# A change to a kernel

A Trainium2 kernel in raw Bass. Each change is traced through the code before it is run; then its result is given, and at the end why.

## The inputs

From the reference program:

~~~python
D_MODEL = 1024
BATCH = 1
SEQ = 256
DEPTH = 1
CTX_LEN = 256
GRID_W = 64
D_RNN = 1024
RNN_HEADS = 4
RNN_HEAD_DIM = D_RNN // RNN_HEADS
CONV_W = 4
LRU_C = 8.0
D_POOL = 1024
POOL_WINDOWS = (2, 4, 8, 16)
POOL_GROUP = D_POOL // len(POOL_WINDOWS)
IN_COLS = 2 * D_RNN + D_POOL + 2 * D_MODEL
N_EXPERTS = 32
TOP_K = 4
D_FF = 1024
SWIGLU_LIMIT = 7.0
SWIGLU_ALPHA = 1.702
EPS = 1e-6
kernel_name = 'hybrid_rglru_pool_moe_block'
_drawn_inputs = setup_inputs
def setup_inputs(seed: int = 0) -> dict:
    key = jax.random.key(seed)
    ks = iter(jax.random.split(key, 40))
    f32 = jnp.float32
    L = DEPTH
    def nrm(shape, scale):
        return jax.random.normal(next(ks), shape, f32) * scale
    def gain(shape):
        return 1.0 + 0.05 * jax.random.normal(next(ks), shape, f32)
    u = jax.random.uniform(next(ks), (L, 2, D_RNN), f32, minval=0.9, maxval=0.999)
    a0 = u ** (1.0 / LRU_C)
    lam = jnp.log(a0) - jnp.log1p(-a0)
    return {
        'x': nrm((BATCH, SEQ, D_MODEL), 1.0),
        'c': nrm((BATCH, D_MODEL), 1.0),
        'ctx': nrm((BATCH, CTX_LEN, D_MODEL), 1.0),
        'c_ctx': nrm((D_MODEL,), 1.0),
        'w_mod': nrm((L, D_MODEL, 6 * D_MODEL), 0.5 * D_MODEL ** -0.5),
        'b_mod': nrm((L, 6 * D_MODEL), 0.02),
        'norm_pre_mix': gain((L, D_MODEL)),
        'norm_post_mix': gain((L, D_MODEL)),
        'norm_pre_ffn': gain((L, D_MODEL)),
        'norm_post_ffn': gain((L, D_MODEL)),
        'w_in': nrm((L, D_MODEL, IN_COLS), D_MODEL ** -0.5),
        'conv_w': nrm((L, CONV_W, D_RNN), CONV_W ** -0.5),
        'conv_b': nrm((L, D_RNN), 0.02),
        'lru_wa': nrm((L, 2, RNN_HEADS, RNN_HEAD_DIM, RNN_HEAD_DIM), RNN_HEAD_DIM ** -0.5),
        'lru_ba': nrm((L, 2, D_RNN), 0.02),
        'lru_wx': nrm((L, 2, RNN_HEADS, RNN_HEAD_DIM, RNN_HEAD_DIM), RNN_HEAD_DIM ** -0.5),
        'lru_bx': nrm((L, 2, D_RNN), 0.02),
        'lru_lambda': lam,
        'pool_w': nrm((L, len(POOL_WINDOWS), POOL_GROUP, POOL_GROUP), POOL_GROUP ** -0.5),
        'pool_scale': 1.0 + 0.1 * jax.random.normal(next(ks), (L, D_POOL), f32),
        'w_rnn_proj': nrm((L, D_RNN, D_MODEL), D_RNN ** -0.5),
        'w_pool_proj': nrm((L, D_POOL, D_MODEL), D_POOL ** -0.5),
        'w_out': nrm((L, D_MODEL, D_MODEL), D_MODEL ** -0.5),
        'router_w': nrm((L, D_MODEL, N_EXPERTS), D_MODEL ** -0.5),
        'router_b': nrm((L, N_EXPERTS), 0.01),
        'exp_w1': nrm((L, N_EXPERTS, D_MODEL, 2 * D_FF), D_MODEL ** -0.5),
        'exp_b1': nrm((L, N_EXPERTS, 2 * D_FF), 0.02),
        'exp_w2': nrm((L, N_EXPERTS, D_FF, D_MODEL), D_FF ** -0.5),
        'exp_b2': nrm((L, N_EXPERTS, D_MODEL), 0.02),
    }
def setup_inputs(seed=0):
    import zlib
    import numpy as np
    out = dict(_drawn_inputs(seed))
    spreads = {}
    factors = {'norm_post_ffn': 4.13, 'lru_ba': 8.0, 'lru_bx': 8.0, 'exp_b1': 8.0, 'exp_b2': 8.0}
    for name, (base, spread) in spreads.items():
        noise = np.random.default_rng([zlib.crc32(name.encode()), seed]).standard_normal(out[name].shape)
        drawn = base * np.exp(spread * noise) if base else spread * noise
        out[name] = __import__('jax').numpy.asarray(drawn.astype(out[name].dtype))
    for name, factor in factors.items():
        out[name] = (out[name] * factor).astype(out[name].dtype)
    return out
~~~

## The kernel

This version passes the check below. Parts that the changes do not touch are left out, as marked.

~~~python
from contextlib import ExitStack
import numpy as np
# ... lines 3 to 9 stand in the diff
ACT = mybir.ActivationFunctionType
AX = mybir.AxisListType
ds = bass.ds
P = 128
D = 1024
KT = D // P
SEQ = 256
CTX = 256
TOK = CTX + SEQ
TT = SEQ // P
# ... lines 20 to 25 left out
E = 32
TOPK = 4
SLOTS = 64
MORE = 16
ITEMS = E + MORE
EPS = 1e-6
LIMIT = 7.0
ALPHA = 1.702
CHUNK = 256
CW = KT * CHUNK
RING = 4
# ... lines 37 to 48 stand in the diff
COL = {}
# ... lines 50 to 54 left out
NVEC = P + 64
# ... lines 56 to 62 stand in the diff
        plan += [("lru", s, None), ("xp", s, "A") if s < 4 else ("gg", s - 4, "A")]
    plan += [("mr", c, "A") for c in range(4)] + [("mp", c, "A") for c in range(4)]
# ... lines 65 to 72 left out
def build(nc, I, out):
    ctx = ExitStack()
    with ctx:
        def sb(name, shape, dt=F32):
# ... lines 77 to 88 stand in the diff
        m1 = sb("m1", [P, 2048])
        m2 = sb("m2", [P, 2048])
        psum = [ctx.enter_context(nc.psum_tensor(f"bank{b}", [P, BANK], F32)) for b in range(8)]
        ident = sb("ident", [P, P])
# ... lines 93 to 102 left out
        modT = sb("modT", [P, 32])
        sT = sb("sT", [P, 2 * KT])
# ... lines 105 to 113 stand in the diff
        tabR = sb("tabR", [1, ITEMS], I32)
        more = sb("more", [1, 1], I32)
# ... lines 116 to 127 left out
        vtok = m1[:, :].rearrange("p (t d) -> p t d", t=TT)
# ... lines 129 to 142 left out
        def tmp(n):
            a = 16384 + n * 1024
# ... lines 145 to 163 stand in the diff
        ixf = RB[:, 80:96].rearrange("p (t k) -> p t k", t=TT)
# ... lines 165 to 174 left out
        exc = RB[0:MORE, 1248:1280]
        look = RB[0:MORE, 192:384].rearrange("p (q n) -> p q n", q=2)
# ... lines 177 to 204 stand in the diff
        read_act, read_dve = sem("read_act"), sem("read_dve")
        ssq_ready, rstd_var, rstd_root, tok_scaled = sem("ssq_ready"), sem("rstd_var"), sem("rstd_root"), sem("tok_scaled")
        silu_th, silu_ready = sem("silu_th"), sem("silu_ready")
        lam_abs, lam_exp, lru_consts = sem("lam_abs"), sem("lam_exp"), sem("lru_consts")
# ... lines 209 to 211 left out
        gelu_ready, yrnn_ready, pool_ready = sem("gelu_ready"), sem("yrnn_ready"), sem("pool_ready")
        merged_ready = sem("merged_ready")
        ssq2_ready, var2, root2, x1_ready, v_ready, ssq3_ready, var3, root3 = (
            sem(n) for n in ("ssq2_ready", "var2", "root2", "x1_ready", "v_ready", "ssq3_ready", "var3", "root3"))
# ... lines 216 to 225 stand in the diff
        plan = front_plan()
        number, reads = {}, {"A": 0, "V": 0}
        read_at = []
        for kind, n, reader in plan:
# ... lines 230 to 242 left out
        for kind, n, _ in plan:
# ... lines 244 to 268 left out
        def chunk_used(n):
# ... lines 270 to 272 left out
            if kind in ("xr", "pw"):
# ... lines 274 to 290 stand in the diff
                while len(src.shape) > 1:
# ... lines 292 to 295 left out
                eng.dma_start(vstage[c - o:c - o + n, o:o + P], src).then_inc(vecs_landed, 16)
        def xrows(src):
            return src.broadcast_to([P, src.shape[-1]])
# ... lines 299 to 306 stand in the diff
                    sp.wait_ge(*chunk_used(n - RING))
                for src, o in parts:
                    r = (n % RING) * CW + o
                    w = int(np.prod(src.shape)) // P
                    dst = ring[:, r:r + w]
                    if len(src.shape) == 4:
                        dst = dst.rearrange("p (g k n) -> p g k n", g=src.shape[1], k=src.shape[2])
                    else:
                        dst = dst.rearrange("p (k n) -> p k n", k=src.shape[1])
                    sp.dma_start(dst, src).then_inc(ring_landed[n % RING], 16)
                if n == chunk_no["mp", 0]:
                    sp.wait_ge(lru_done, 2 * HEADS)
                    for r, g in enumerate(ROW_GROUP):
                        sp.dma_start(rows[:, r, :], xrows(I["b_mod"][0:1, g * D:(g + 1) * D])).then_inc(brow_landed, 16)
                    for r, name in enumerate(("norm_post_mix", "norm_pre_ffn", "norm_post_ffn")):
                        sp.dma_start(nrow[:, r, :], xrows(I[name])).then_inc(nrow_landed, 16)
# ... lines 323 to 341 stand in the diff
            sp.wait_ge(out_written, 16 * TT)
        @block.gpsimd
        def _(pool):
# ... lines 345 to 355 left out
            g.affine_select(out=upper[:, :], in_=upper[:, :], compare_op=ALU.is_gt, fill=0.0, base=0,
                            pattern=[[1, P]], channel_multiplier=-1).then_inc(consts_ready, 1)
# ... lines 358 to 364 stand in the diff
            g.memset(xz[:, :, 0:PAD], 0.0)
# ... lines 366 to 393 left out
            for gi in range(4):
# ... lines 395 to 413 left out
                g.tensor_tensor(xs, a[:, :, 8:72], xs, ALU.subtract).then_inc(pool_ready, 1)
                pool.wait_ge(pool_ready, gi + 1)
# ... lines 416 to 432 stand in the diff
            job = [0]
# ... lines 434 to 439 left out
            def end_job(ins):
                job[0] += 1
                ins.then_inc(job_done, 1)
# ... lines 443 to 448 left out
            for kind, n, _ in plan:
# ... lines 450 to 465 left out
                if kind == "xr" and n == 0:
                    pe.wait_ge(read_act, read_at[number["xt", KT - 2]][1])
                    pe.wait_ge(read_dve, read_at[number["xt", KT - 1]][1])
                if kind == "mod" and n == 0:
                    pe.wait_ge(silu_ready, 1)
                b = start_job()
# ... lines 472 to 482 stand in the diff
                        last = mm(b[0:2, 0:CHUNK], sT[:, 2 * k:2 * k + 2], w[:, k, :], start=(k == 0), stop=(k == KT - 1))
# ... lines 484 to 535 left out
                elif kind == "vt":
                    for t in range(TT):
                        if n == 0:
                            pe.wait_ge(v_ready, t + 1)
                        for kk in range(2):
                            k = 2 * n + kk
                            last = nc.tensor.transpose(b[:, kk * SEQ + t * P:kk * SEQ + (t + 1) * P],
# ... lines 543 to 548 stand in the diff
                        for k in range(KT):
# ... lines 550 to 559 left out
                elif kind == "ct":
# ... lines 561 to 563 left out
                    end_job(last)
# ... lines 565 to 681 stand in the diff
            chain = [0]
# ... lines 683 to 686 left out
            def job_of(kind, n):
                act.wait_ge(job_done, number[kind, n] + 1)
                return bank_of(kind, n)
# ... lines 690 to 701 left out
            for k in range(0, KT, 2):
                b = job_of("xt", k)
                for s in range(2):
                    m = 1 - s
                    ins = a.activation(uT[:, k, s * CTX:(s + 1) * CTX], b[:, s * CTX:(s + 1) * CTX], ACT.Identity,
                                       bias=modT[:, 2 * k + m:2 * k + m + 1], scale=amod[:, 2 * k + m:2 * k + m + 1])
# ... lines 708 to 746 left out
            for gi in range(4):
                b = job_of("pw", gi)
                for j in range(2):
                    c = COL["pool_scale"] + 2 * gi + j
# ... lines 751 to 761 stand in the diff
            for c in range(4):
# ... lines 763 to 767 left out
                for t in range(TT):
# ... lines 769 to 788 stand in the diff
                ins.then_inc(read_act, 1)
            act.wait_ge(neg_max, 1)
            for t in range(TT):
# ... lines 792 to 862 stand in the diff
        @block.vector
        def _(dve):
# ... lines 865 to 870 left out
            def job_of(kind, n):
                dve.wait_ge(job_done, number[kind, n] + 1)
                return bank_of(kind, n)
            def col(name, n=0, w=1):
# ... lines 875 to 925 left out
            v.tensor_tensor(modT[:, :].rearrange("p (j s) -> p j s", s=2), b[:, 0:32].rearrange("p (j s) -> p j s", s=2),
                            bm, ALU.add).then_inc(read_dve, 1)
            dve.wait_ge(read_dve, read_at[number["mt", 0]][1])
            am = amod[:, :].rearrange("p (k s) -> p k s", s=2)
# ... lines 930 to 937 stand in the diff
# ... lines 938 to 998 left out
            for n in range(8):
                b = job_of("rs", n)
                r = rows[:, n // 2, (n % 2) * 512:(n % 2 + 1) * 512]
                v.tensor_tensor(r, r, b[:, :], ALU.add).then_inc(read_dve, 1)
            dve.wait_ge(read_dve, read_at[number["rs", 7]][1])
            v.tensor_tensor(rows[:, 0, :], rows[:, 0, :], nrow[:, 0, :], ALU.mult)
# ... lines 1005 to 1014 stand in the diff
                gb = rows[:, 0:1, r].broadcast_to([P, TT, CHUNK])
# ... lines 1016 to 1072 left out
            def one_hot(e, r):
                for t in range(TT):
                    ins = v.tensor_scalar(sel[:, t, :], slotno[:, ds(r * 128, SLOTS)], rank[:, ds(e + t * E, 1)], None,
                                          ALU.is_equal)
                ins.then_inc(sel_ready, 1)
            def weighted(e, r):
                for t in range(TT):
                    ins = v.tensor_scalar(selw[:, t, :], slotno[:, ds(r * 128, 128)], rank[:, ds(e + t * E, 1)],
                                          comb[:, ds(e + t * E, 1)], ALU.is_equal, ALU.mult)
# ... lines 1082 to 1091 stand in the diff
# ... lines 1092 to 1103 left out
# ... lines 1104 to 1185 stand in the diff
            tail = [0]
            def then(ins):
# ... lines 1188 to 1197 stand in the diff
            v.tensor_scalar(small[:, 38:40], small[:, 36:38], 1.0 / D, EPS, ALU.mult, ALU.add).then_inc(var4, 1)
# ... lines 1199 to 1220 left out
~~~

## The check

Each version is built for the chip and then run in the instruction-level simulator with its race detector on. The run must end, and the outputs must be finite and agree with the reference within bounds. A version can fail by a data race, a semaphore race, a deadlock, NaN or inf, wrong values, a read of memory that it has not written, or a refusal by the build. The simulator fills memory that was never written with NaN and refuses most reads of bytes that still belong to an earlier tile.

## Change 1, to the kernel above

~~~diff
--- before.py
+++ after.py
@@ -3,7 +3,6 @@
 import concourse.bass as bass
 from concourse import mybir
 F32 = mybir.dt.float32
-F32R = mybir.dt.float32r
 I32 = mybir.dt.int32
 U32 = mybir.dt.uint32
 ALU = mybir.AluOpType
@@ -37,12 +36,9 @@
 BANK = 512
 CPI = 12
 HALF = 512
-HIS = 4
-AHEAD = HIS - 1
-BLOCK_COL = [0, D, HALF, D + HALF]
-DVE_COLS = 3 * HALF
 ARENA = 12 * CW
-ARENA_CHUNKS = ARENA // CW - HIS
+WSLOTS = ARENA // CW + RING
+LAST = (E - 1) * CPI
 ROWS1 = [("c", 8), ("c_ctx", 8), ("norm_pre_mix", 8), ("norm_post_mix", 8), ("norm_pre_ffn", 8),
          ("norm_post_ffn", 8), ("b_mod", 48), ("conv_w", 32)]
 ROWS2 = [("conv_b", 8), ("lru_ba", 16), ("lru_bx", 16), ("lru_lambda", 16), ("pool_scale", 8)]
@@ -56,7 +52,7 @@
 def front_plan():
     plan = [("vec", 0, "V")]
     plan += [("mod", c, "V") for c in range(8)]
-    plan += [("mt", 0, "V"), ("b1", 0, "V")]
+    plan += [("mt", 0, "V")]
     plan += [("xt", k, "AV"[k % 2]) for k in range(KT)]
     plan += [("xr", j, "A") for j in range(KT)]
     for s in range(2 * HEADS):
@@ -77,12 +73,9 @@
             return ctx.enter_context(nc.sbuf_tensor(name, shape, dt))
         def sem(name):
             return ctx.enter_context(nc.semaphore(name))
-        arena_at = -(-nc.sbuf_base // 32) * 32
         arena = sb("arena", [P, ARENA])
-        ring_at = -(-nc.sbuf_base // 32) * 32
         ring = sb("ring", [P, RING * CW])
         bufA = sb("bufA", [P, 4096])
-        bufB_at = -(-nc.sbuf_base // 32) * 32
         bufB = sb("bufB", [P, 4096])
         gbuf = sb("gbuf", [P, 2048])
         hbuf = sb("hbuf", [P, 2048])
@@ -105,9 +98,9 @@
         small = sb("small", [P, 160])
         lamw = sb("lamw", [P, 8 * 16])
         amod = sb("amod", [P, 2 * KT])
-        folder = sb("folder", [P, SLOTS])
         stat = sb("stat", [P, 32])
-        b1T = sb("b1T", [P, 512])
+        b1r = sb("b1r", [P, HALF])
+        bsel = sb("bsel", [P, 4 * SLOTS])
         rw = sb("rw", [P, KT * E])
         rb = sb("rb", [P, E])
         tabE = sb("tabE", [1, ITEMS], I32)
@@ -145,19 +138,8 @@
             return arena[:, a:a + 1024].rearrange("p (j t) -> p j t", j=2)
         thr, thi, tnh, dec, rt, amul, bb, hs = (tmp(n) for n in range(8))
         nrow = arena[:, 21504:24576].rearrange("p (r d) -> p r d", r=3)
-        def alias(name, n, at):
-            return nc.alloc_sbuf_tensor_at(name, [P, n], F32R, offset=at)
-        def as_chunk(t):
-            return t[:, :].rearrange("p (k n) -> p k n", k=4)
-        whi = [as_chunk(alias(f"whi{q}", CW, arena_at + 4 * CW * q)) for q in range(HIS)]
-        raw, wlo = [], []
-        for c in range(CPI):
-            if c < ARENA_CHUNKS:
-                o, buf, at = (HIS + c) * CW, arena, arena_at
-            else:
-                o, buf, at = (c - ARENA_CHUNKS) * CW, ring, ring_at
-            raw.append(buf[:, o:o + CW].rearrange("p (k n) -> p k n", k=4))
-            wlo.append(as_chunk(alias(f"wlo{c}", CW, at + 4 * o)))
+        wslot = [(arena if n * CW < ARENA else ring)[:, n * CW % ARENA:n * CW % ARENA + CW].rearrange(
+            "p (k n) -> p k n", k=2) for n in range(WSLOTS)]
         RB = bufB
         lg = RB[:, 0:64].rearrange("p (t e) -> p t e", t=TT)
         mx = RB[:, 64:80].rearrange("p (t k) -> p t k", t=TT)
@@ -177,28 +159,28 @@
         tabf = RB[0:MORE, 384:386]
         ixu = sb("ixu", [P, 16], U32)
         b2s = gbuf[0:E, 0:1024]
-        b1stage = m2[:, 1024:1536].rearrange("p (n q) -> p n q", n=4)
         rank_v = rank[:, :].rearrange("p (t e) -> p t e", t=TT)
         comb_v = comb[:, :].rearrange("p (t e) -> p t e", t=TT)
         sel = bufB[:, 1408:1536].rearrange("p (t c) -> p t c", t=TT)
         selw = bufB[:, 1536:1792].rearrange("p (t c) -> p t c", t=TT)
         gt = bufB[:, 1792:2048]
-        xhl = alias("xhl", 1024, bufB_at + 4 * 2048)[:, :].rearrange("p (k q c) -> p k q c", k=KT, q=2)
-        ahl = alias("ahl", 1024, bufB_at + 4 * 3072)[:, :].rearrange("p (k q c) -> p k q c", k=KT, q=2)
-        zS = [gbuf[:, 1024 + q * 512:1536 + q * 512] for q in range(2)]
-        yS = m2[:, 0:1024]
+        xg = bufB[:, 2048:2560].rearrange("p (h j c) -> p h j c", h=2, j=4)
+        xgt = bufB[:, 2560:3072]
+        actT = bufB[:, 3072:3584].rearrange("p (h j c) -> p h j c", h=2, j=4)
+        yS = bufB[:, 3584:4096]
+        glu, sg = (gbuf[:, 1024 + q * HALF:1536 + q * HALF] for q in range(2))
+        lin, actf = (m2[:, q * HALF:(q + 1) * HALF] for q in range(2))
         mout = m2[:, :].rearrange("p (t d) -> p t d", t=TT)
-        glu, lin, sg, actf = (m2[:, 1024 + q * 256:1280 + q * 256] for q in range(4))
+        bselq = bsel[:, :].rearrange("p (q c) -> p q c", q=4)
         ring_landed = [sem(f"ring_landed{r}") for r in range(RING)]
-        expert_landed = [sem(f"expert_landed{c}") for c in range(CPI)]
+        expert_landed = [sem(f"expert_landed{n}") for n in range(WSLOTS)]
         vecs_landed, tokens_landed, late_landed = sem("vecs_landed"), sem("tokens_landed"), sem("late_landed")
-        xres_landed = sem("xres_landed")
-        hi_done, lo_dve, lo_pool = sem("hi_done"), sem("lo_dve"), sem("lo_pool")
+        xres_landed, b2_landed = sem("xres_landed"), sem("b2_landed")
         w_used = sem("w_used")
         gmod_landed = [sem(f"gmod_landed{n}") for n in range(2)]
         sums_ready, brow_landed, nrow_landed, rows_ready = sem("sums_ready"), sem("brow_landed"), sem("nrow_landed"), sem("rows_ready")
-        z_ready, fold_done, xlo_ready, ahi_ready, alo_ready = (
-            sem(n) for n in ("z_ready", "fold_done", "xlo_ready", "ahi_ready", "alo_ready"))
+        bsel_ready, xgt_ready, xT_done, xg_ready = sem("bsel_ready"), sem("xgt_ready"), sem("xT_done"), sem("xg_ready")
+        actT_done, actT_ready = sem("actT_done"), sem("actT_ready")
         out_written = sem("out_written")
         consts_ready, pads_ready = sem("consts_ready"), sem("pads_ready")
         job_done = sem("job_done")
@@ -216,10 +198,10 @@
         neg_max, exps_ready, mask_ready, comb_ready = (
             sem(n) for n in ("neg_max", "exps_ready", "mask_ready", "comb_ready"))
         table_ready, table_done, items_ready = sem("table_ready"), sem("table_done"), sem("items_ready")
-        sel_ready, selw_ready, gather_done, xhi_ready = sem("sel_ready"), sem("selw_ready"), sem("gather_done"), sem("xhi_ready")
+        sel_ready, selw_ready, gather_done = sem("sel_ready"), sem("selw_ready"), sem("gather_done")
         glu_ready, sig_ready, act_ready = sem("glu_ready"), sem("sig_ready"), sem("act_ready")
-        gt_done, gt_ready, y_ready, scatter_done = (
-            sem(n) for n in ("gt_done", "gt_ready", "y_ready", "scatter_done"))
+        spread_done, gt_ready, y_ready, scatter_done = (
+            sem(n) for n in ("spread_done", "gt_ready", "y_ready", "scatter_done"))
         ssq4_ready, var4, root4, out_ready = sem("ssq4_ready"), sem("var4"), sem("root4"), sem("out_ready")
         act_warm = sem("act_warm")
         act_chain, dve_chain, pool_chain, tail_chain = sem("act_chain"), sem("dve_chain"), sem("pool_chain"), sem("tail_chain")
@@ -274,17 +256,16 @@
                 m += {"xr": 1, "pw": 3}[kind]
             return job_done, number[kind, m] + 1
         NF = len(chunks)
-        def lo_wait(eng, i, c):
-            eng.wait_ge(lo_dve, i * CPI + (c + 1))
-            eng.wait_ge(lo_pool, i * CPI + (c + 1))
-        def block_of(c):
-            return (c // 2, c % 2) if c < 8 else (4 + c % 2, (c - 8) // 2)
+        def slot_of(i, c):
+            return ((i if isinstance(i, int) else E - 1) * CPI + c) % WSLOTS
+        def landed_at(i, c):
+            if isinstance(i, int):
+                return 16 * ((i * CPI + c) // WSLOTS + 1)
+            return i * 16 + 16 * ((LAST + c) // WSLOTS + 1 - (E - 1))
         def expert_src(e, c):
-            b, q = block_of(c)
-            w, col = (I["exp_w1"], BLOCK_COL[b]) if b < 4 else (I["exp_w2"], (b - 4) * HALF)
-            return w[0, ds(e, 1), q * 512:(q + 1) * 512, col:col + HALF].rearrange("a (k p) n -> p (a k) n", p=P)
-        def flat(chunk):
-            return chunk.rearrange("p k n -> p (k n)")
+            w, col = (I["exp_w1"], c // 4 * D) if c < 8 else (I["exp_w2"], 0)
+            r = c % 4 * 256
+            return w[0, ds(e, 1), r:r + 256, col:col + D].rearrange("a (k p) n -> p (a k) n", p=P)
         def load_vectors(eng, names):
             for name, n in names:
                 src = I[name]
@@ -299,8 +280,9 @@
         block = ctx.enter_context(nc.Block())
         @block.sync
         def _(sp):
-            def load_expert(e, c):
-                sp.dma_start(raw[c], expert_src(e, c)).then_inc(expert_landed[c], 16)
+            def load_expert(i, e, c):
+                s = slot_of(i, c)
+                sp.dma_start(wslot[s], expert_src(e, c)).then_inc(expert_landed[s], 16)
             load_vectors(sp, (ROWS1 + ROWS2)[0::2])
             for n, parts in enumerate(chunks):
                 if n >= RING:
@@ -323,19 +305,21 @@
                 if n == chunk_no["rp", 0]:
                     sp.wait_ge(yrnn_ready, 1)
                     sp.dma_start(x1, I["x"][0].rearrange("(t p) d -> p t d", p=P)).then_inc(xres_landed, 16)
-            for c in range(CPI):
-                if c == 0:
+            for n in range(E * CPI):
+                if n == 0:
                     sp.wait_ge(rows_ready, 1)
-                if c == ARENA_CHUNKS:
+                if n == ARENA // CW:
                     sp.wait_ge(*chunk_used(NF - 1))
-                load_expert(0, c)
+                if n >= WSLOTS:
+                    sp.wait_ge(w_used, n - WSLOTS + 1)
+                load_expert(n // CPI, n // CPI, n % CPI)
             sp.wait_ge(items_ready, 1)
             last_item = sp.value_load(more[0:1, 0:1], min_val=0, max_val=MORE - 1) + (E - 1)
-            with sp.Fori(1, last_item + 1) as i:
+            with sp.Fori(E, last_item + 1) as i:
                 e = sp.value_load(tabE[0:1, ds(i, 1)], min_val=0, max_val=E - 1)
                 for c in range(CPI):
                     sp.wait_ge(w_used, (i - 1) * CPI + (c + 1))
-                    load_expert(e, c)
+                    load_expert(i, e, c)
             for t in range(TT):
                 sp.wait_ge(out_ready, t + 1)
                 sp.dma_start(out[0, t * P:(t + 1) * P, :], x1[:, t, :]).then_inc(out_written, 16)
@@ -358,7 +342,6 @@
             pool.dma_start(xin[:, 0:2, :], I["ctx"][0].rearrange("(t p) d -> p t d", p=P)).then_inc(tokens_landed, 16)
             pool.dma_start(xin[:, 2:4, :], I["x"][0].rearrange("(t p) d -> p t d", p=P)).then_inc(tokens_landed, 16)
             pool.wait_ge(consts_ready, 1)
-            g.tensor_tensor(folder[:, :], ident[:, 0:SLOTS], ident[:, SLOTS:P], ALU.add)
             g.memset(xrp[:, :, :, 0:2], 0.0)
             g.memset(xrp[:, :, :, CP - 1:CP], 0.0)
             xz = xpp[:, :, :, :].rearrange("p g r q -> p (g r) q")
@@ -416,17 +399,19 @@
             pool.wait_ge(conv_done, KT)
             for q in range(8, 16):
                 gmod_sum(q)
-            def make_lo(i, c):
-                pool.wait_ge(hi_done, i * CPI + (c + 1))
-                g.tensor_tensor(flat(wlo[c])[:, DVE_COLS:], flat(raw[c])[:, DVE_COLS:],
-                                flat(whi[c % HIS])[:, DVE_COLS:].bitcast(F32), ALU.subtract).then_inc(lo_pool, 1)
-            for c in range(CPI):
-                make_lo(0, c)
+            unit = ident[:, :].rearrange("p (q e) -> p e q", q=4)
+            def bias_rows_of(e):
+                one = unit[:, ds(e, 1), :].rearrange("p a q -> p q a").broadcast_to([P, 4, SLOTS])
+                g.tensor_copy(bselq, one).then_inc(bsel_ready, 1)
+            bias_rows_of(0)
+            for i in range(E - 1):
+                pool.wait_ge(w_used, i * CPI + 1)
+                bias_rows_of(i + 1)
             pool.wait_ge(items_ready, 1)
             last_item = pool.value_load(more[0:1, 0:1], min_val=0, max_val=MORE - 1) + (E - 1)
-            with pool.Fori(1, last_item + 1) as i:
-                for c in range(CPI):
-                    make_lo(i, c)
+            with pool.Fori(E - 1, last_item) as i:
+                pool.wait_ge(w_used, i * CPI + 1)
+                bias_rows_of(pool.value_load(tabE[0:1, ds(i + 1, 1)], min_val=0, max_val=E - 1))
         @block.tensor
         def _(pe):
             mm = nc.tensor.matmul
@@ -472,11 +457,6 @@
                 if kind == "vec":
                     nc.tensor.transpose(b[:, 0:P], vstage[:, 0:P], ident[:, :])
                     end_job(nc.tensor.transpose(b[:, P:P + 64], vstage[0:64, P:2 * P], ident[0:64, 0:64]))
-                elif kind == "b1":
-                    pe.wait_ge(late_landed, 16 * 3)
-                    for q in range(4):
-                        last = nc.tensor.transpose(b[:, q * P:(q + 1) * P], b1stage[:, q, :], ident[:, :])
-                    end_job(last)
                 elif kind == "mod":
                     w = arrive("mod", n).rearrange("p (k n) -> p k n", k=KT)
                     for k in range(KT):
@@ -543,6 +523,7 @@
                                                        vtok[:, t, k * P:(k + 1) * P], ident[:, :])
                     end_job(last)
                 elif kind == "lg":
+                    pe.wait_ge(late_landed, 16 * 6)
                     pe.wait_ge(read_act, read_at[number["vt", 2]][1])
                     pe.wait_ge(read_dve, read_at[number["vt", 3]][1])
                     for t in range(TT):
@@ -565,117 +546,112 @@
             def bank_read(b):
                 reader, count = read_at[max(n for n in range(JOBS) if 4 + n % 4 == b)]
                 pe.wait_ge(read_act if reader == "A" else read_dve, count)
-            def gather():
-                for k in range(KT):
-                    for t in range(TT):
-                        last = mm(psum[7][:, k * SLOTS:(k + 1) * SLOTS], vtok[:, t, k * P:(k + 1) * P], sel[:, t, :],
+            def gather(n):
+                pe.wait_ge(sel_ready, n + 1)
+                for t in range(TT):
+                    for h in range(2):
+                        last = mm(psum[6][h * SLOTS:(h + 1) * SLOTS, :], sel[:, t, :], vtok[:, t, h * HALF:(h + 1) * HALF],
                                   start=(t == 0), stop=(t == TT - 1))
                 last.then_inc(gather_done, 1)
-            def chunk(i, c, stat):
-                if c < CPI:
-                    b, q = block_of(c)
-                    pe.wait_ge(hi_done, i * CPI + (c + 1))
-                    lo_wait(pe, i, c)
-                    for k in range(4):
-                        lhs = stat[:, 4 * q + k].rearrange("p q c -> p (q c)")
-                        for n, w in enumerate((whi[c % HIS], wlo[c])):
-                            last = mm(psum[4 + b % 2][:, :], lhs, w[:, k, :],
-                                      start=(q == 0 and k == 0 and n == 0), stop=(q == 1 and k == 3 and n == 1))
+            def turn_tokens(n):
+                pe.wait_ge(xgt_ready, n + 1)
+                for j in range(4):
+                    last = nc.tensor.transpose(psum[4][:, j * P:(j + 1) * P], xgt[:, j * P:(j + 1) * P], ident[:, :])
+                last.then_inc(xT_done, 1)
+            def first_map(i, q):
+                for c in range(4 * q, 4 * q + 4):
+                    s = slot_of(i, c)
+                    pe.wait_ge(expert_landed[s], landed_at(i, c))
+                    for kk in range(2):
+                        k = 2 * (c % 4) + kk
+                        for h in range(2):
+                            last = mm(psum[4 + q][h * SLOTS:(h + 1) * SLOTS, :], xg[:, k // 4, k % 4, :],
+                                      wslot[s][:, kk, h * HALF:(h + 1) * HALF], start=False, stop=(k == KT - 1))
                     last.then_inc(w_used, 1)
-            def fold(i, b):
-                pe.wait_ge(z_ready, i * 4 + (b + 1))
-                o = (b % 2) * 256
-                for f in range(4):
-                    last = mm(psum[6][:, o + f * SLOTS:o + (f + 1) * SLOTS], zS[b % 2][:, f * P:(f + 1) * P],
-                              folder[:, :], start=True, stop=True)
-                last.then_inc(fold_done, 1)
-            def spread():
+            def second_map(i):
+                for c in range(8, 12):
+                    s = slot_of(i, c)
+                    pe.wait_ge(expert_landed[s], landed_at(i, c))
+                    for kk in range(2):
+                        k = 2 * (c % 4) + kk
+                        for h in range(2):
+                            last = mm(psum[6][h * SLOTS:(h + 1) * SLOTS, :], actT[:, k // 4, k % 4, :],
+                                      wslot[s][:, kk, h * HALF:(h + 1) * HALF], start=(k == 0), stop=(k == KT - 1))
+                    last.then_inc(w_used, 1)
+            def scatter(n):
+                pe.wait_ge(gt_ready, n + 1)
+                pe.wait_ge(y_ready, n + 1)
                 for t in range(TT):
-                    last = nc.tensor.transpose(psum[7][:, t * P:(t + 1) * P], selw[:, t, :], ident[:, :])
-                last.then_inc(gt_done, 1)
-            def scatter(halves=(0, 1)):
-                for half in halves:
-                    for t in range(TT):
-                        last = mm(psum[2 * t + half][:, :], gt[:, t * P:(t + 1) * P], yS[:, half * 512:(half + 1) * 512],
+                    for h in range(2):
+                        r = slice(h * SLOTS, (h + 1) * SLOTS)
+                        last = mm(psum[2 * t + h][:, :], gt[r, t * P:(t + 1) * P], yS[r, :],
                                   start=False, stop=False, skip_group_check=True)
                     last.then_inc(scatter_done, 1)
             def bias_rows():
                 pe.wait_ge(read_dve, read_at[number["ct", 0]][1])
-                pe.wait_ge(late_landed, 16 * 4)
+                pe.wait_ge(b2_landed, 16)
                 pe.wait_ge(gates_read, 2 * HEADS)
                 for t in range(TT):
                     for half in range(2):
                         mm(psum[2 * t + half][:, :], combT[:, t * P:(t + 1) * P], b2s[:, half * 512:(half + 1) * 512],
                            start=True, stop=False, skip_group_check=True)
             def item(i, first=False, last=False):
-                pe.wait_ge(xhi_ready, i + 1)
-                pe.wait_ge(xlo_ready, i + 1)
+                pe.wait_ge(bsel_ready, i + 1)
+                pe.wait_ge(xg_ready, i + 1)
                 if first:
-                    bank_read(4)
+                    pe.wait_ge(late_landed, 16 * 6)
                     bank_read(5)
                 else:
-                    pe.wait_ge(y_ready, i * 2 - 1)
-                chunk(i, 0, xhl)
-                chunk(i, 1, xhl)
-                if not first:
-                    pe.wait_ge(y_ready, i * 2)
-                chunk(i, 2, xhl)
-                chunk(i, 3, xhl)
-                if first:
-                    pe.wait_ge(items_ready, 1)
-                fold(i, 0)
+                    pe.wait_ge(gt_ready, i)
+                for q in range(4):
+                    h = q % 2
+                    mm(psum[4 + q // 2][h * SLOTS:(h + 1) * SLOTS, :], bselq[:, q, :], b1r[:, :], start=True, stop=False)
+                first_map(i, 0)
+                first_map(i, 1)
                 if first:
                     bias_rows()
                 else:
-                    scatter()
+                    scatter(i - 1)
+                if not last:
+                    gather(i + 1)
+                pe.wait_ge(act_ready, i + 1)
+                if first:
+                    pe.wait_ge(items_ready, 1)
+                for j in range(4):
+                    turned = nc.tensor.transpose(psum[7][:, j * P:(j + 1) * P], actf[:, j * P:(j + 1) * P], ident[:, :])
+                turned.then_inc(actT_done, 1)
+                if not last:
+                    turn_tokens(i + 1)
                 pe.wait_ge(selw_ready, i + 1)
-                spread()
-                chunk(i, 4, xhl)
-                chunk(i, 5, xhl)
-                pe.wait_ge(glu_ready, i * 2 + 1)
-                fold(i, 1)
-                chunk(i, 6, xhl)
-                chunk(i, 7, xhl)
-                pe.wait_ge(act_ready, i * 2 + 1)
-                fold(i, 2)
-                pe.wait_ge(ahi_ready, i * 2 + 1)
-                pe.wait_ge(alo_ready, i * 2 + 1)
-                chunk(i, 8, ahl)
-                pe.wait_ge(glu_ready, i * 2 + 2)
-                fold(i, 3)
-                chunk(i, 9, ahl)
-                if not last:
-                    pe.wait_ge(sel_ready, i + 2)
-                    pe.wait_ge(gt_ready, i + 1)
-                    gather()
-                pe.wait_ge(ahi_ready, i * 2 + 2)
-                pe.wait_ge(alo_ready, i * 2 + 2)
-                chunk(i, 10, ahl)
-                chunk(i, 11, ahl)
-            pe.wait_ge(sel_ready, 1)
+                for t in range(TT):
+                    turned = nc.tensor.transpose(psum[5][:, t * P:(t + 1) * P], selw[:, t, :], ident[:, :])
+                turned.then_inc(spread_done, 1)
+                pe.wait_ge(actT_ready, i + 1)
+                second_map(i)
+            bank_read(6)
+            gather(0)
+            bank_read(4)
+            turn_tokens(0)
+            pe.wait_ge(table_ready, 1)
             bank_read(7)
-            gather()
-            pe.wait_ge(table_ready, 1)
-            bank_read(6)
             for q in range(2):
-                last = mm(psum[6][0:1, q * MORE:(q + 1) * MORE], tabf[:, q:q + 1], ident[0:MORE, 0:MORE],
+                last = mm(psum[7][0:1, q * MORE:(q + 1) * MORE], tabf[:, q:q + 1], ident[0:MORE, 0:MORE],
                           start=True, stop=True)
             last.then_inc(table_done, 1)
             item(0, first=True)
+            for i in range(1, E - 1):
+                item(i)
             last_item = pe.value_load(more[0:1, 0:1], min_val=0, max_val=MORE - 1) + (E - 1)
-            with pe.Fori(1, last_item) as i:
+            with pe.Fori(E - 1, last_item) as i:
                 item(i)
             item(last_item, last=True)
-            pe.wait_ge(gt_ready, last_item + 1)
-            for half in range(2):
-                pe.wait_ge(y_ready, last_item * 2 + (half + 1))
-                scatter((half,))
+            scatter(last_item)
         @block.scalar
         def _(act):
             a = nc.scalar
             load_vectors(act, (ROWS1 + ROWS2)[1::2])
-            act.dma_start(b1stage, I["exp_b1"][0].rearrange("e (f q) -> (e f) q", q=P).rearrange(
-                "(n r) q -> r n q", r=P)).then_inc(late_landed, 16)
+            for q in range(4):
+                act.dma_start(b1r[q * E:(q + 1) * E, :], I["exp_b1"][0][:, q * HALF:(q + 1) * HALF]).then_inc(late_landed, 16)
             act.dma_start(rw[:, :].rearrange("p (k e) -> p k e", k=KT),
                           I["router_w"][0].rearrange("(k p) e -> p k e", p=P)).then_inc(late_landed, 16)
             act.dma_start(rb[:, :], I["router_b"].broadcast_to([P, E])).then_inc(late_landed, 16)
@@ -751,11 +727,6 @@
                     ins = a.activation(ypT[:, 2 * gi + j, :], b[:, j * SEQ:(j + 1) * SEQ], ACT.Copy,
                                        scale=vecT[:, c:c + 1])
                 ins.then_inc(read_act, 1)
-            def make_hi(i, c):
-                act.wait_ge(expert_landed[c], 16 * i + 16)
-                if not (isinstance(i, int) and i * CPI + c < HIS):
-                    act.wait_ge(w_used, i * CPI + (c + 1 - HIS))
-                a.activation(flat(whi[c % HIS]), flat(raw[c]), ACT.Copy).then_inc(hi_done, 1)
             a.activation(stat[:, 16:18], ones[:, 0:2], ACT.Sqrt).then_inc(act_warm, 1)
             act.wait_ge(act_warm, 1)
             act.wait_ge(job_done, number["rp", 3] + 1)
@@ -769,20 +740,15 @@
                     a.activation(bufB[:, t * CHUNK:(t + 1) * CHUNK], mlat[:, t, c * CHUNK:(c + 1) * CHUNK], ACT.Square,
                                  accum_out=small[:, 64 + 4 * t + c:65 + 4 * t + c]).then_inc(ssq2_ready, 1)
                 act.wait_ge(ssq2_ready, 2 * c + 2)
-                if c == 2:
-                    make_hi(0, 0)
             act.wait_ge(var2, 1)
             a.activation(stat[:, 16:18], stat[:, 14:16], ACT.Sqrt).then_inc(root2, 1)
-            make_hi(0, 1)
             for t in range(TT):
                 act.wait_ge(x1_ready, t + 1)
                 a.activation(bufB[:, t * D:(t + 1) * D], x1[:, t, :], ACT.Square,
                              accum_out=stat[:, 20 + t:21 + t]).then_inc(ssq3_ready, 1)
-            act.dma_start(b2s, I["exp_b2"][0]).then_inc(late_landed, 16)
+            act.dma_start(b2s, I["exp_b2"][0]).then_inc(b2_landed, 16)
             act.wait_ge(var3, 1)
             a.activation(stat[:, 24:26], stat[:, 22:24], ACT.Sqrt).then_inc(root3, 1)
-            make_hi(0, 2)
-            make_hi(0, 3)
             for n in (0, 2):
                 b = job_of("vt", n)
                 ins = a.activation(m2[:, n * 512:(n + 1) * 512], b[:, :], ACT.Copy)
@@ -792,71 +758,35 @@
                 a.activation(ew[:, t, :], mx[:, t, 0:TOPK], ACT.Exp, bias=stat[:, 28 + t:29 + t],
                              accum_out=stat[:, 30 + t:31 + t]).then_inc(exps_ready, 1)
             def take_tokens(n):
-                act.wait_ge(gather_done, n)
-                a.activation(xhl[:, :, 0, :], psum[7][:, :].rearrange("p (k c) -> p k c", k=KT),
-                             ACT.Copy).then_inc(xhi_ready, 1)
-            def take_block(i, c):
-                b, _ = block_of(c)
-                act.wait_ge(w_used, i * CPI + (c + 1))
-                dst = zS[b % 2] if b < 4 else yS[:, (b - 4) * 512:(b - 3) * 512]
-                a.activation(dst, psum[4 + b % 2][:, :], ACT.Copy).then_inc(z_ready if b < 4 else y_ready, 1)
-            def sigmoid(i, p):
-                act.wait_ge(glu_ready, i * 2 + (p + 1))
+                act.wait_ge(gather_done, n + 1)
+                a.activation(xgt, psum[6][:, :], ACT.Copy).then_inc(xgt_ready, 1)
+                act.wait_ge(xT_done, n + 1)
+                a.activation(xg, psum[4][:, :].rearrange("p (j h c) -> p h j c", j=4, h=2), ACT.Copy).then_inc(xg_ready, 1)
+            def item(i, last=False):
+                act.wait_ge(glu_ready, i + 1)
                 a.activation(sg, glu, ACT.Sigmoid, scale=ALPHA).then_inc(sig_ready, 1)
-            def act_hi(i, p):
-                act.wait_ge(act_ready, i * 2 + (p + 1))
-                a.activation(ahl[:, 4 * p:4 * p + 4, 0, :], actf.rearrange("p (f c) -> p f c", f=4),
-                             ACT.Copy).then_inc(ahi_ready, 1)
-            def item(i, last=False):
-                def ahead(c):
-                    n = c + AHEAD
-                    if isinstance(i, int) and i * CPI + n < HIS:
-                        return
-                    if n < CPI:
-                        make_hi(i, n)
-                    elif not last:
-                        make_hi(i + 1, n - CPI)
-                ahead(0)
-                ahead(1)
-                take_block(i, 1)
-                ahead(2)
-                ahead(3)
-                take_block(i, 3)
-                ahead(4)
-                sigmoid(i, 0)
-                act.wait_ge(gt_done, i + 1)
-                a.activation(gt, psum[7][:, 0:SEQ], ACT.Copy).then_inc(gt_ready, 1)
-                ahead(5)
-                take_block(i, 5)
-                ahead(6)
-                act_hi(i, 0)
-                ahead(7)
-                take_block(i, 7)
-                ahead(8)
-                sigmoid(i, 1)
-                ahead(9)
-                act_hi(i, 1)
                 if not last:
-                    take_tokens(i + 2)
-                ahead(10)
-                take_block(i, 10)
-                ahead(11)
-                take_block(i, 11)
-            take_tokens(1)
-            item(0)
+                    take_tokens(i + 1)
+                act.wait_ge(spread_done, i + 1)
+                a.activation(gt, psum[5][:, 0:SEQ], ACT.Copy).then_inc(gt_ready, 1)
+                act.wait_ge(w_used, i * CPI + CPI)
+                a.activation(yS, psum[6][:, :], ACT.Copy).then_inc(y_ready, 1)
+            take_tokens(0)
+            for i in range(E - 1):
+                item(i)
             act.wait_ge(items_ready, 1)
             last_item = act.value_load(more[0:1, 0:1], min_val=0, max_val=MORE - 1) + (E - 1)
-            with act.Fori(1, last_item) as i:
+            with act.Fori(E - 1, last_item) as i:
                 item(i)
             item(last_item, last=True)
             a.activation(small[:, 40:42], ones[:, 0:2], ACT.Sqrt).then_inc(act_warm, 1)
-            for half in range(2):
-                act.wait_ge(scatter_done, last_item * 2 + (half + 1))
-                for t in range(TT):
+            for t in range(TT):
+                act.wait_ge(scatter_done, last_item * 2 + (t + 1))
+                for half in range(2):
                     n = 2 * half + t
                     a.activation(gbuf[:, 0:512], psum[2 * t + half][:, :], ACT.Square,
                                  accum_out=small[:, 32 + n:33 + n]).then_inc(ssq4_ready, 1)
-                    act.wait_ge(ssq4_ready, n + 1)
+                    act.wait_ge(ssq4_ready, 2 * t + half + 1)
             act.wait_ge(act_warm, 2)
             act.wait_ge(var4, 1)
             a.activation(small[:, 40:42], small[:, 38:40], ACT.Sqrt).then_inc(root4, 1)
@@ -930,8 +860,6 @@
             gb = col("norm_pre_mix", 0, 8).rearrange("p (k s) -> p k s", s=1).broadcast_to([P, KT, 2])
             v.scalar_tensor_tensor(am, modT[:, 16:32].rearrange("p (k s) -> p k s", s=2), 1.0, gb,
                                    ALU.add, ALU.mult).then_inc(mod_ready, 1)
-            b = job_of("b1", 0)
-            v.tensor_copy(b1T[:, :], b[:, :]).then_inc(read_dve, 1)
             dve.wait_ge(mod_ready, 1)
             for k in range(1, KT, 2):
                 b = job_of("xt", k)
@@ -1005,10 +933,6 @@
             v.scalar_tensor_tensor(rows[:, 1, :], rows[:, 1, :], 1.0, nrow[:, 1, :], ALU.add, ALU.mult)
             v.tensor_tensor(rows[:, 3, :], rows[:, 3, :], nrow[:, 2, :], ALU.mult).then_inc(rows_ready, 1)
             dve.wait_ge(rows_ready, 1)
-            def make_lo(i, c):
-                dve.wait_ge(hi_done, i * CPI + (c + 1))
-                v.tensor_tensor(flat(wlo[c])[:, 0:DVE_COLS], flat(raw[c])[:, 0:DVE_COLS],
-                                flat(whi[c % HIS])[:, 0:DVE_COLS].bitcast(F32), ALU.subtract).then_inc(lo_dve, 1)
             for c in range(4):
                 dve.wait_ge(ssq2_ready, 2 * c + 2)
                 r = slice(c * CHUNK, (c + 1) * CHUNK)
@@ -1082,10 +1006,6 @@
                 ins.then_inc(selw_ready, 1)
             one_hot(0, 0)
             weighted(0, 0)
-            def take_tokens(n):
-                dve.wait_ge(xhi_ready, n)
-                v.tensor_tensor(xhl[:, :, 1, :], psum[7][:, :].rearrange("p (k c) -> p k c", k=KT),
-                                xhl[:, :, 0, :].bitcast(F32), ALU.subtract).then_inc(xlo_ready, 1)
             dve.wait_ge(read_dve, read_at[number["rk", 0]][1])
             for r in range(3):
                 ins = v.tensor_scalar(ovr[:, r, :], cnt, float(SLOTS * (r + 1)), None, ALU.is_gt)
@@ -1104,82 +1024,43 @@
             v.tensor_reduce(tabf, look, AX.X, ALU.add).then_inc(table_ready, 1)
             b = job_of("ct", 0)
             v.tensor_copy(combT, b[0:E, 0:SEQ]).then_inc(read_dve, 1)
-            for c in range(HIS):
-                make_lo(0, c)
             v.tensor_copy(tabE[:, 0:E], ecol[0:1, 0:E])
             v.memset(tabR[:, 0:E], 0)
-            take_tokens(1)
             dve.wait_ge(table_done, 1)
-            v.tensor_copy(tabE[:, E:ITEMS], psum[6][0:1, 0:MORE])
-            v.tensor_copy(tabR[:, E:ITEMS], psum[6][0:1, MORE:2 * MORE]).then_inc(items_ready, 1)
+            v.tensor_copy(tabE[:, E:ITEMS], psum[7][0:1, 0:MORE])
+            v.tensor_copy(tabR[:, E:ITEMS], psum[7][0:1, MORE:2 * MORE]).then_inc(items_ready, 1)
             dve.wait_ge(items_ready, 1)
-            last_item = dve.value_load(more[0:1, 0:1], min_val=0, max_val=MORE - 1) + (E - 1)
             base = chain[0]
-            CH = 6
+            STEPS = 2
             def item(i, last=False):
                 def step(ins, n):
                     ins.then_inc(dve_chain, 1)
-                    dve.wait_ge(dve_chain, i * CH + (base + n))
-                def ahead(c):
-                    n = c + AHEAD
-                    if isinstance(i, int) and i * CPI + n < HIS:
-                        return
-                    if n < CPI:
-                        make_lo(i, n)
-                    elif not last:
-                        make_lo(i + 1, n - CPI)
-                def biased(p, half, dst):
-                    dve.wait_ge(fold_done, i * 4 + (2 * p + half + 1))
-                    bias = b1T[:, ds(e0 * 16 + (8 * half + 4 * p), 4)].rearrange("p (f c) -> p f c", c=1).broadcast_to(
-                        [P, 4, SLOTS])
-                    step(v.tensor_tensor(dst.rearrange("p (f c) -> p f c", f=4),
-                                         psum[6][:, half * 256:half * 256 + 256].rearrange("p (f c) -> p f c", f=4),
-                                         bias, ALU.add), 3 * p + half + 1)
-                def gate(p):
-                    biased(p, 0, glu)
-                    v.tensor_scalar(glu, glu, LIMIT, None, ALU.min).then_inc(glu_ready, 1)
-                def linear(p):
-                    dve.wait_ge(glu_ready, i * 2 + (p + 1))
-                    biased(p, 1, lin)
-                    dve.wait_ge(sig_ready, i * 2 + (p + 1))
-                    v.tensor_scalar(lin, lin, LIMIT, -LIMIT, ALU.min, ALU.max)
-                    step(v.tensor_tensor(sg, glu, sg, ALU.mult), 3 * p + 3)
-                    v.scalar_tensor_tensor(actf, lin, 1.0, sg, ALU.add, ALU.mult).then_inc(act_ready, 1)
-                def act_lo(p):
-                    dve.wait_ge(ahi_ready, i * 2 + (p + 1))
-                    v.tensor_tensor(ahl[:, 4 * p:4 * p + 4, 1, :], actf.rearrange("p (f c) -> p f c", f=4),
-                                    ahl[:, 4 * p:4 * p + 4, 0, :].bitcast(F32), ALU.subtract).then_inc(alo_ready, 1)
-                e0 = dve.value_load(tabE[0:1, ds(i, 1)], min_val=0, max_val=E - 1)
+                    dve.wait_ge(dve_chain, i * STEPS + (base + n))
                 if not last:
-                    e1 = dve.value_load(tabE[0:1, ds(i + 1, 1)], min_val=0, max_val=E - 1)
-                    r1 = dve.value_load(tabR[0:1, ds(i + 1, 1)], min_val=0, max_val=3)
-                ahead(0)
+                    if isinstance(i, int):
+                        e1, r1 = i + 1, 0
+                    else:
+                        e1 = dve.value_load(tabE[0:1, ds(i + 1, 1)], min_val=0, max_val=E - 1)
+                        r1 = dve.value_load(tabR[0:1, ds(i + 1, 1)], min_val=0, max_val=3)
+                    dve.wait_ge(gather_done, i + 1)
+                    one_hot(e1, r1)
+                dve.wait_ge(w_used, i * CPI + 4)
+                v.tensor_scalar(glu, psum[4][:, :], LIMIT, None, ALU.min).then_inc(glu_ready, 1)
+                dve.wait_ge(glu_ready, i + 1)
+                dve.wait_ge(sig_ready, i + 1)
+                step(v.tensor_tensor(sg, glu, sg, ALU.mult), 1)
+                dve.wait_ge(w_used, i * CPI + 8)
+                step(v.tensor_scalar(lin, psum[5][:, :], LIMIT, -LIMIT, ALU.min, ALU.max), 2)
+                v.scalar_tensor_tensor(actf, lin, 1.0, sg, ALU.add, ALU.mult).then_inc(act_ready, 1)
+                dve.wait_ge(actT_done, i + 1)
+                v.tensor_copy(actT, psum[7][:, :].rearrange("p (j h c) -> p h j c", j=4, h=2)).then_inc(actT_ready, 1)
                 if not last:
-                    one_hot(e1, r1)
-                ahead(1)
-                ahead(2)
-                ahead(3)
-                ahead(4)
-                gate(0)
-                ahead(5)
-                linear(0)
-                ahead(6)
-                act_lo(0)
-                if not last:
-                    dve.wait_ge(gt_done, i + 1)
+                    dve.wait_ge(spread_done, i + 1)
                     weighted(e1, r1)
-                ahead(7)
-                gate(1)
-                ahead(8)
-                linear(1)
-                ahead(9)
-                act_lo(1)
-                if not last:
-                    take_tokens(i + 2)
-                ahead(10)
-                ahead(11)
-            item(0)
-            with dve.Fori(1, last_item) as i:
+            for i in range(E - 1):
+                item(i)
+            last_item = dve.value_load(more[0:1, 0:1], min_val=0, max_val=MORE - 1) + (E - 1)
+            with dve.Fori(E - 1, last_item) as i:
                 item(i)
             item(last_item, last=True)
             fs = small[:, 32:36].rearrange("p (h t) -> p h t", t=TT)
@@ -1188,10 +1069,10 @@
                 tail[0] += 1
                 ins.then_inc(tail_chain, 1)
                 dve.wait_ge(tail_chain, tail[0])
-            for half in range(2):
-                r = slice(half * 512, (half + 1) * 512)
-                for t in range(TT):
-                    dve.wait_ge(ssq4_ready, 2 * half + t + 1)
+            for t in range(TT):
+                for half in range(2):
+                    r = slice(half * HALF, (half + 1) * HALF)
+                    dve.wait_ge(ssq4_ready, 2 * t + half + 1)
                     ins = v.tensor_tensor(mout[:, t, r], psum[2 * t + half][:, :], rows[:, 3, r], ALU.mult)
             then(ins)
             then(v.tensor_tensor(small[:, 36:38], fs[:, 0, :], fs[:, 1, :], ALU.add))
~~~

### Trace

1. Hunks in order.
   - Constants: F32R and the HIS/AHEAD names go; WSLOTS = 12 + 4 = 16 and LAST = 31*12 = 372.
   - Plan: job ("b1", 0) goes.
   - SBUF: `folder` and `b1T` go; `b1r` [P,512] and `bsel` [P,256] come.
   - Views: `wslot` replaces whi, raw and wlo. xg, xgt, actT and yS lie in bufB; glu and sg in gbuf; lin and actf in m2.
   - Semaphores: 16 `expert_landed`, `b2_landed`, and the bsel/xgt/xT/xg/actT/spread set.
   - SP loads 384 chunks statically, then runs a loop from item E.
   - Pool builds bias selectors. PE gets a new item pipeline on banks 4 to 7. ACT and DVE get matching items. The tail is ordered by t.

2. Weight slots. `wslot[n]` gives 0..11 in arena; n = 12 gives `12*CW % ARENA` = 0 in ring, and n = 15 ends at column 8192, the ring's end. Static chunk n=0 uses slot 0 and n=16 reuses it after `w_used >= 1`. Chunk 200 uses slot 8 after w_used 185, when chunk 184, the slot's last owner, is done. Chunk 383 uses slot 15 after 368.

3. Do dynamic items agree? `slot_of` gives (372+c)%16 = 4+c, so 4..15. For item 31, `landed_at` is i*16 + 16*(23+1-31) = 496-112 = 384, the 24th load. Static chunk 372 has 372//16+1 = 24 as well. Item 32 reuses slot 4+c after w_used 31*12+c+1 and needs 400, the 25th load. With `more` = 1 the SP loop (32,33) and the others (31,32) run once, and `item(last_item)` handles 32. Each slot has one DMA in flight, so each count of 16 has one meaning.

4. First loads. Slots 0..3 now land in arena columns 0..8191 after `rows_ready`; before, ACT wrote there only after job rp 3. Is anything live there? The views on that region and the place of the rs jobs in the plan are left out, so this stays unproved. The ring slots wait `chunk_used(NF - 1)`, the last front chunk consumed by PE.

5. Source shape. `expert_src` takes 256 rows by 1024 columns as (p, 2, 1024), matching `wslot`. c//4*D gives gate then linear, as the old BLOCK_COL did. k = 2*(c%4)+kk runs 0..7.

6. Bias. `unit[:, e, :]` is ident column q*32+e, so `bselq[p,q,c]` is 1 at p = q*32+e. `b1r[q*E:(q+1)*E]` holds `exp_b1` quarter q. The four matmuls hit bank 4 halves 0,1 and bank 5 halves 0,1. `start=True` on partitions 64..127 clears only those quadrants by the PSUM page of the Trainium skill, so the lower half keeps its bits. Each whole half is then written and `first_map` adds to it.

7. Who fills `b1r`, and is the count right? Four b1r loads, rw and rb make 96; `item` waits 16*6, and so does "lg" for rw. The b2 load has its own `b2_landed`. Pool rewrites bsel after `w_used >= i*CPI + 1`, which follows item i's bias matmuls; static trips produce 1..31 and the loop from 31 produces 32 on. Totals agree.

8. Layout. Bank 6 row h*64+c holds x[c, h*512+n]. Transposing block j puts h*512+j*128+p at column j*128+h*64+c, and the copy `"p (j h c) -> p h j c"` makes xg[:, k//4, k%4] the right block. actT repeats this. yS rows h*64+c hold output half h. The scatter needs gt to repeat slots in rows 64..127; the old kernel's 128-row yS had hi and lo parts summed through the same 128-column `selw`, so slotno repeats.

9. Could scatter's row tiles collide? h=0 reads partitions 0..63 and writes bank 2t; h=1 reads 64..127 and writes 2t+1. Neighbouring row tiles never share a bank. Bias_rows' start, a 32-row tile on all four banks, lies an item earlier, and PE's wait for `actT_ready` between proves it complete, since the transposes behind `actT_done` follow it.

10. Bank 4. turn_tokens(i+1) writes it after `act_ready >= i+1`; DVE had waited on its own glu_ready before making act, so its read is finished. The next bias matmul waits xg_ready, ACT's read. Bank 5: lin's read completes through `step`, then the spread writes; the next bias waits `gt_ready >= i`.

11. Bank 6. gather(i+1) follows scatter(i-1), which waited `y_ready >= i`. second_map(i) follows turn_tokens(i+1), which waited `xgt_ready >= i+2`. For the last item no gather occurs and y_ready covers it. Bank 7: the prior actT read is closed by `actT_ready`, and the table read in item 0 by `items_ready`.

12. SBUF hazards. gt and yS are rewritten after spread_done and w_used i*12+12, both later on PE than scatter(i-1); the skill says matmuls complete in program order. sel is rewritten after gather_done i+1, selw after spread_done i+1. actT is written after actT_done i+1, later than second_map(i-1). actf's overwrite follows the previous actT_done. sg is rewritten by ACT after the next glu_ready, which follows DVE's wait for actT_done and so the actf read of sg.

13. Is there a cycle? Item 0: PE runs bias and first_map; DVE makes glu at w_used 4; ACT makes sg; PE gathers on sel_ready 2, which DVE supplied before glu. ACT takes tokens while DVE makes act; PE transposes, then turn_tokens(1) on xgt_ready 2; spread on selw_ready 1; actT_ready from DVE; then y. Item 15 adds scatter(14), needing y_ready 15 from ACT's previous item. Start-up: PE needs table_ready and DVE gives it without needing the gather; the ct read likewise. No cycle closes.

14. Chain: two `step` increments per item match STEPS = 2. Tail: scatter_done rises once per t, so last_item*2+t+1 fits; ssq4_ready is 2t+half+1 on both sides; fs still separates (h t). DVE reads each bank after ACT's square of it.

15. Could combT be destroyed by lin in m2 before bias_rows? Its address is left out. glu in gbuf[1024:] replaces zS, also written before bias_rows; b2s uses columns below 1024.

16. Space. The printed resizing adds 512+256-64-512 = 192 floats, 768 bytes per partition; the total cannot be formed. Four more semaphores for weights are modest. fp32 matmuls with 64-column outputs at partition 64 are legal column tiles.

17. No fault is found. The riskiest new access is the weight DMA into arena columns 0..8191, ordered by `sp.wait_ge(rows_ready, 1)`; whether the old users are finished then rests on unseen lines. The riskiest access visible in full, gather(i+1) into bank 6, is closed by scatter's `pe.wait_ge(y_ready, n + 1)`. A pass is forecast, with a data race as the main alternative.

Verdict before the run: it passes the check (chance of passing: 77 in 100).

### Result

The version passed the check. It also gave the right result on a Trainium2 chip.

## Why change 1 passed

A near version failed with a data race:

~~~text
RaceCondition: Single-core race (core 0)
READ(rw) without proper synchronization with prior op WRITE(rw) that updates late_landed to 80, but this READ only waited on late_landed >= 0. The prior op is SDMA packets on HWDGE queue of Activation (qActDynamicHW) engines 0,1,2,3,4,5,6,7,8,9,10,11,12,13,14,15 (#10 on engine 0).
Prior Instruction I-5422 : ACT DMACopy out=[dt.float32@rw_set:[[256, 128], [32, 8], [1, 32]]] in=[dt.float32@in_router_w_set:[[32, 128], [4096, 8], [1, 32]]] queue=qActDynamicHW mode=Copy oob_is_err=True cce_op=AluOpType.bypass single_packet=False ant_dge_precooked=True  update:S[late_landed]+=16
[cut]
~~~

From that version to this one:

~~~diff
--- before.py
+++ after.py
@@ -176,5 +176,5 @@
         expert_landed = [sem(f"expert_landed{n}") for n in range(WSLOTS)]
         vecs_landed, tokens_landed, late_landed = sem("vecs_landed"), sem("tokens_landed"), sem("late_landed")
-        xres_landed = sem("xres_landed")
+        xres_landed, b2_landed = sem("xres_landed"), sem("b2_landed")
         w_used = sem("w_used")
         gmod_landed = [sem(f"gmod_landed{n}") for n in range(2)]
@@ -524,4 +524,5 @@
                     end_job(last)
                 elif kind == "lg":
+                    pe.wait_ge(late_landed, 16 * 6)
                     pe.wait_ge(read_act, read_at[number["vt", 2]][1])
                     pe.wait_ge(read_dve, read_at[number["vt", 3]][1])
@@ -589,5 +590,5 @@
             def bias_rows():
                 pe.wait_ge(read_dve, read_at[number["ct", 0]][1])
-                pe.wait_ge(late_landed, 16 * 7)
+                pe.wait_ge(b2_landed, 16)
                 pe.wait_ge(gates_read, 2 * HEADS)
                 for t in range(TT):
@@ -746,5 +747,5 @@
                 a.activation(bufB[:, t * D:(t + 1) * D], x1[:, t, :], ACT.Square,
                              accum_out=stat[:, 20 + t:21 + t]).then_inc(ssq3_ready, 1)
-            act.dma_start(b2s, I["exp_b2"][0]).then_inc(late_landed, 16)
+            act.dma_start(b2s, I["exp_b2"][0]).then_inc(b2_landed, 16)
             act.wait_ge(var3, 1)
             a.activation(stat[:, 24:26], stat[:, 22:24], ACT.Sqrt).then_inc(root3, 1)
~~~

The easiest place to break was the router weights. The removed `("b1", 0)` job held PE's wait `pe.wait_ge(late_landed, 16 * 3)`, which covered the b1stage, `rw` and `rb` loads, so every later job, "lg" included, inherited it. With the job gone, the only printed waits left on that semaphore would come in `item` and `bias_rows`, after "lg". The new `pe.wait_ge(late_landed, 16 * 6)` at "lg" replaces it: four `b1r` loads, `rw` and `rb` make 96.

The near version lacks that line. Its message names the `rw` DMA, the fifth on the semaphore (`updates late_landed to 80`), and a READ that waited on `late_landed >= 0`. The reader is cut off; it is likely an "lg" matmul.

The private `b2_landed` keeps the count exact. ACT issues the `b2s` load before the "vt" jobs, so it can be in flight when PE waits for 96. On a shared semaphore its engines' increments could stand in for an unfinished earlier load; the Trainium skill's DMA page states this for two DMAs in flight. Six loads with a wait for all six leave no such gap. Adding only the "lg" wait was not run.

The trace in hindsight. The forecast was right. Step 7 came nearest: it counted 96, found the wait at "lg" and noted the separate `b2_landed`. It did not say that the removed b1 job had carried PE's old wait, nor why b2 needs its own semaphore, and step 17 ranked other accesses as riskiest. Steps 4 and 15 left doubts on unseen lines (old users of arena columns 0..8191, the address of combT), and step 8 inferred the repetition of slotno; the simulator pass and the right result on the chip settle these for this kernel. Recounted and confirmed: 384 and 400 for items 31 and 32, 185 for chunk 200, and 768 bytes of growth.

To carry over. When a change deletes a job from an engine's queue, list the DMA waits inside it and find which later reads on that engine relied on them. When such a wait is re-created, check that no further DMA on the same semaphore can stand in for an unfinished earlier load when it is met.
